# A change to a kernel

A Trainium2 kernel in Tile. Each change is traced through the code before it is run; then its result is given, and at the end why.

## The inputs

From the reference program:

~~~python
D_MODEL = 1024
BATCH = 1
SEQ = 512
DEPTH = 1
DEC_BATCH = 1
DEC_SEQ = 512
PAST_LEN = 128
N_HEADS = 16
N_KV_HEADS = 4
HEAD_DIM = 64
Q_PER_KV = N_HEADS // N_KV_HEADS
WINDOW = 128
BLOCK = 128
N_BUCKETS = 32
MAX_DISTANCE = 128
ATTN_Q = N_HEADS * HEAD_DIM
ATTN_KV = N_KV_HEADS * HEAD_DIM
NEG_INF = -1e30
SSM_WIDTH = D_MODEL
SSM_GROUP = 16
SSM_GROUPS = SSM_WIDTH // SSM_GROUP
SSM_STATE = 64
N_DIR = 2
DT_MIN = 0.001
DT_MAX = 0.1
D_FF = 4 * D_MODEL
EPS = 1e-6
IN_SPLITS = (ATTN_Q, ATTN_Q + ATTN_KV, ATTN_Q + 2 * ATTN_KV,
             ATTN_Q + 2 * ATTN_KV + SSM_WIDTH,
             ATTN_Q + 2 * ATTN_KV + SSM_WIDTH + D_MODEL)
IN_COLS = ATTN_Q + 2 * ATTN_KV + SSM_WIDTH + 2 * D_MODEL
kernel_name = "hybrid_s5_window_gqa_encoder"
_drawn_inputs = setup_inputs
def setup_inputs(seed: int = 0) -> dict:
    key = jax.random.key(seed)
    ks = jax.random.split(key, 24)
    nrm = jax.random.normal
    f32 = jnp.float32
    G, P, C = SSM_GROUPS, SSM_STATE, SSM_GROUP
    lam_im_base = jnp.broadcast_to(jnp.pi * jnp.arange(P, dtype=f32), (DEPTH, N_DIR, G, P))
    return {
        "x_prompt": nrm(ks[0], (BATCH, SEQ, D_MODEL), f32),
        "x_sample": nrm(ks[1], (DEC_BATCH, DEC_SEQ, D_MODEL), f32),
        "rel_table": 0.2 * nrm(ks[2], (N_BUCKETS, N_HEADS), f32),
        "ln1": 1.0 + 0.02 * nrm(ks[3], (DEPTH, D_MODEL), f32),
        "w_in": nrm(ks[4], (DEPTH, D_MODEL, IN_COLS), f32) * D_MODEL ** -0.5,
        "q_gain": 1.0 + 0.02 * nrm(ks[5], (DEPTH, HEAD_DIM), f32),
        "k_gain": 1.0 + 0.02 * nrm(ks[6], (DEPTH, HEAD_DIM), f32),
        "sink": 0.5 * nrm(ks[7], (DEPTH, N_HEADS), f32),
        "lam_re": -0.5 + 0.01 * nrm(ks[8], (DEPTH, N_DIR, G, P), f32),
        "lam_im": lam_im_base + 0.01 * nrm(ks[9], (DEPTH, N_DIR, G, P), f32),
        "log_dt": jax.random.uniform(ks[10], (DEPTH, N_DIR, G), f32,
                                     math.log(DT_MIN), math.log(DT_MAX)),
        "b_re": nrm(ks[11], (DEPTH, N_DIR, G, P, C), f32) * (2.0 * C) ** -0.5,
        "b_im": nrm(ks[12], (DEPTH, N_DIR, G, P, C), f32) * (2.0 * C) ** -0.5,
        "c_re": nrm(ks[13], (DEPTH, N_DIR, G, C, P), f32) * (2.0 * P) ** -0.5,
        "c_im": nrm(ks[14], (DEPTH, N_DIR, G, C, P), f32) * (2.0 * P) ** -0.5,
        "d_skip": nrm(ks[15], (DEPTH, SSM_WIDTH), f32),
        "w_glu": nrm(ks[16], (DEPTH, D_MODEL, D_MODEL), f32) * D_MODEL ** -0.5,
        "b_glu": 0.01 * nrm(ks[17], (DEPTH, D_MODEL), f32),
        "w_out": nrm(ks[18], (DEPTH, D_MODEL, D_MODEL), f32) * D_MODEL ** -0.5,
        "ln2": 1.0 + 0.02 * nrm(ks[19], (DEPTH, D_MODEL), f32),
        "w_up": nrm(ks[20], (DEPTH, D_MODEL, D_FF), f32) * D_MODEL ** -0.5,
        "w_down": nrm(ks[21], (DEPTH, D_FF, D_MODEL), f32) * D_FF ** -0.5,
    }
def setup_inputs(seed=0):
    import zlib
    import numpy as np
    out = dict(_drawn_inputs(seed))
    spreads = {}
    factors = {'rel_table': 4.861,
     'ln1': 8.0,
     'q_gain': 8.0,
     'k_gain': 8.0,
     'sink': 8.0,
     'lam_re': 64.0,
     'lam_im': 19.862,
     'log_dt': 160.856,
     'b_re': 38.84,
     'b_im': 39.208,
     'c_re': 37.603,
     'c_im': 39.056,
     'b_glu': 64.0,
     'ln2': 8.66}
    for name, (base, spread) in spreads.items():
        noise = np.random.default_rng([zlib.crc32(name.encode()), seed]).standard_normal(out[name].shape)
        drawn = base * np.exp(spread * noise) if base else spread * noise
        out[name] = __import__('jax').numpy.asarray(drawn.astype(out[name].dtype))
    for name, factor in factors.items():
        out[name] = (out[name] * factor).astype(out[name].dtype)
    return out
~~~

## The kernel

This version passes the check below. Parts that the changes do not touch are left out, as marked.

~~~python
import math
from contextlib import ExitStack
import numpy as np
import concourse.bass as bass
import concourse.tile as tile
from concourse import mybir
from concourse.masks import make_identity
from concourse._compat import with_exitstack
F32 = mybir.dt.float32
F32R = mybir.dt.float32r
I32 = mybir.dt.int32
AF = mybir.ActivationFunctionType
ALU = mybir.AluOpType
AX = mybir.AxisListType
P = 128
D = 1024
SEQ = 512
NTOK = 1024
NT = NTOK // P
KT = D // P
NSEQ = 2
HALF = 512
CB = 256
N_HEADS = 16
N_KV = 4
G = 4
# ... lines 27 to 29 left out
N_BUCKETS = 32
MAX_DISTANCE = 128
NEG_INF = -1e30
LINE = 512
GROUPS = 64
STATE = 64
CH = 16
T = 8
NCHUNK = SEQ // T
SB = 8
LATE = 3
SI = 4
SG = 4
SH = 2
# ... lines 44 to 50 left out
ROUND_MAGIC = 12582912.0
TWO_PI_1 = 6.28125
TWO_PI_2 = 0.0019350051879882812
TWO_PI_3 = 3.0199159819567e-07
@with_exitstack
def hybrid_layer(ctx, tc, x, xT, rel, onehot, ln1, w_qkv, w_ug, q_gain, k_gain, sink, lam_re, lam_im, log_dt,
                 b_re, b_im, c_re, c_im, d_skip, w_glu, b_glu, w_out, ln2, w_up, w_down, out):
    nc = tc.nc
    V, S, PE, GP, SP = nc.vector, nc.scalar, nc.tensor, nc.gpsimd, nc.sync
    DRAM, PSUM = bass.MemoryType.DRAM, bass.MemoryType.PSUM
    const = ctx.enter_context(tc.tile_pool(name="const", bufs=1))
    small = ctx.enter_context(tc.tile_pool(name="small", bufs=4))
    dram = ctx.enter_context(tc.tile_pool(name="dram", bufs=1, space=DRAM))
    front = ExitStack()
    ps_acc = front.enter_context(tc.tile_pool(name="ps_acc", bufs=3, space=PSUM))
    ps_s = front.enter_context(tc.tile_pool(name="ps_s", bufs=2, space=PSUM))
    ps_t = front.enter_context(tc.tile_pool(name="ps_t", bufs=2, space=PSUM))
    ps_o = front.enter_context(tc.tile_pool(name="ps_o", bufs=1, space=PSUM))
    opers = ExitStack()
    def acc():
        return ps_acc.tile([P, 512], F32, tag="acc", name="acc")
    def tps():
        return ps_t.tile([P, 512], F32, tag="tps", name="tps")
    def sps():
        return ps_s.tile([P, 512], F32, tag="sps", name="sps")
# ... lines 76 to 82 stand in the diff
    gs_scr = dram.tile([KT, P, NTOK], F32, name="gs_scr")
    mix_scr = dram.tile([KT, P, NTOK], F32, name="mix_scr")
    x1_scr = dram.tile([NTOK, D], F32, name="x1_scr")
    a_scr = dram.tile([7, P, NPAIR, HALF], F32, name="a_scr")
    rs_scr = dram.tile([NSEQ, N_HEADS, HALF], F32, name="rs_scr")
    line_one = dram.tile([N_HEADS, LINE], F32, name="line_one")
    line_scr = dram.tile([N_HEADS, P, LINE], F32, name="line_scr")
    ident = const.tile([P, P], F32, name="ident")
    make_identity(nc, ident)
# ... lines 92 to 96 left out
    nsink = const.tile([P, N_HEADS], F32, name="nsink")
    def load_column(src, sub):
        hi = cpool.tile([P, KT, P], F32R, tag="c_hi", name="c_hi")
        lo = cpool.tile([P, KT, P], F32R, tag="c_lo", name="c_lo")
        for i in range(2):
            sl = slice(i * KT // 2, (i + 1) * KT // 2)
            raw = cpool.tile([P, KT // 2, P], F32, tag="c_raw", name="c_raw")
            SP.dma_start(raw, src[:, sl, :])
            S.copy(hi[:, sl, :], raw)
            sub(lo[:, sl, :], raw, hi[:, sl, :].bitcast(F32))
        return hi, lo
    def mm3(ps, a, b, first, last):
        PE.matmul(ps, a[0], b[0], start=first, stop=False)
        PE.matmul(ps, a[0], b[1], start=False, stop=False)
        PE.matmul(ps, a[1], b[0], start=False, stop=last)
    def proj_T(w, m, act):
        ps = acc()
# ... lines 114 to 120 left out
    class Gate:
# ... lines 122 to 132 left out
        def multiply(self, n):
            for i in range(self.k, min(self.k + n, 6 * KT)):
# ... lines 135 to 137 left out
                PE.matmul(self.ps[s], self.w[p == 2][:, k, :], hT[s][p == 1][:, k, :],
                          start=i % (3 * KT) == 0, stop=i % (3 * KT) == 3 * KT - 1)
            self.k += n
        def evacuate(self, s):
            if s == 0:
                self.sg = evp.tile([P, NTOK], F32, tag="ev", name="sg")
            if self.kind == "ga":
                S.activation(self.sg[:, s * HALF:(s + 1) * HALF], self.ps[s], AF.Sigmoid)
            else:
                S.copy(self.sg.rearrange("p (t s k) -> p t s k", t=T, s=NSEQ)[:, :, s, :],
                       self.ps[s].rearrange("p (k t) -> p t k", t=T))
            if s == 1:
                S.dma_start((ga_scr if self.kind == "ga" else gs_scr)[self.c], self.sg)
        def whole(self):
            for i in range(2):
                self.load(i)()
            for s in range(NSEQ):
# ... lines 155 to 158 left out
    def u_store(c, up):
        for t in range(T):
            SP.dma_start(u_scr[t, :, c * 8:(c + 1) * 8].rearrange("c g k -> g c k"),
                         up[:, t].rearrange("p s k -> p (s k)"))
    hpool_cm = tc.tile_pool(name="hpool", bufs=1, side="right")
    hpool = hpool_cm.__enter__()
    hT = [[hpool.tile([P, KT, HALF], F32R, name=f"hT{s}_{i}") for i in range(2)] for s in range(NSEQ)]
    evp_cm = tc.tile_pool(name="evp", bufs=2)
    evp = evp_cm.__enter__()
    cpool_cm = tc.tile_pool(name="cpool", bufs=2)
# ... lines 169 to 182 stand in the diff
        lr, li, ldt = c64("lr"), c64("li"), c64("ldt")
        for d in range(2):
            S.dma_start(ldt[d * 64:(d + 1) * 64, :], log_dt[d:d + 1, :].to_broadcast([64, GROUPS]))
        S.dma_start(li, lam_im)
        S.dma_start(lr, lam_re)
        ln1_sb = xin.tile([P, KT], F32, name="ln1_sb", bufs=1)
        S.dma_start(ln1_sb, ln1)
        ones = xin.tile([P, P], F32, name="ones", bufs=1)
        V.memset(ones, 1.0)
        V.memset(lbt, 0.0)
        rows, columns, first_w = {}, {}, []
        def x_rows(s):
            for t in range(s * 4, s * 4 + 4):
                rows[t] = xin.tile([P, D], F32, tag="xt", name="xt", bufs=4)
                SP.dma_start(rows[t], x[t * P:(t + 1) * P, :])
        def x_columns(s):
            for k in range(KT):
# ... lines 200 to 205 stand in the diff
            first_w.append((raw, [xin.tile([P, KT, P], F32R, tag=tag, name=tag) for tag in ("uw_hi", "uw_lo")]))
        x_columns(0)
# ... lines 208 to 213 stand in the diff
        SP.dma_start(nsink, sink.to_broadcast([P, N_HEADS]))
        def exp_exact(dst, src):
            n, r, q = c64("ex_n"), c64("ex_r"), c64("ex_q")
            V.tensor_scalar(r, src, -87.0, 88.5, op0=ALU.max, op1=ALU.min)
            V.tensor_scalar(n, r, 1.0 / math.log(2.0), ROUND_MAGIC, op0=ALU.mult, op1=ALU.add)
            V.tensor_scalar_add(n, n, -ROUND_MAGIC)
            V.scalar_tensor_tensor(r, n, -LN2_HI, r, op0=ALU.mult, op1=ALU.add)
            V.scalar_tensor_tensor(r, n, -LN2_LO, r, op0=ALU.mult, op1=ALU.add)
            V.tensor_scalar(q, r, 1.0 / 5040.0, 1.0 / 720.0, op0=ALU.mult, op1=ALU.add)
            V.tensor_mul(q, q, r)
            for cf in (1.0 / 120.0, 1.0 / 24.0, 1.0 / 6.0, 0.5, 1.0):
                V.scalar_tensor_tensor(q, q, cf, r, op0=ALU.add, op1=ALU.mult)
            V.tensor_scalar_add(q, q, 1.0)
            bits = sc.tile([P, GROUPS], I32, tag="ex_i", name="ex_i")
            V.tensor_scalar(bits, n, 127.0, 8388608.0, op0=ALU.add, op1=ALU.mult)
            V.tensor_mul(dst, q, bits.bitcast(F32))
        dt, mag, ang, kk = c64("dt"), c64("mag"), c64("ang"), c64("kk")
        root, spread_ps = {}, {}
        def row_root(t):
            junk = xin.tile([P, D], F32, tag="rn_junk", name="rn_junk", bufs=1)
            ss = small.tile([P, 1], F32, tag="ss", name="ss")
            S.activation(junk, rows[t], AF.Square, scale=D ** -0.5, accum_out=ss)
# ... lines 236 to 247 stand in the diff
            hi, lo = [q[:, k, :] for q in hT[s]]
            S.copy(hi, xn)
            return lambda: V.tensor_sub(lo, xn, hi.bitcast(F32))
        def weight_half(raw, w, i):
            sl = slice(i * KT // 2, (i + 1) * KT // 2)
            S.copy(w[0][:, sl, :], raw)
            return lambda: V.tensor_sub(w[1][:, sl, :], raw, w[0][:, sl, :].bitcast(F32))
        second_w = [cpool.tile([P, KT, P], F32R, tag=tag, name=tag) for tag in ("c_hi", "c_lo")]
        second_raw = []
        for i in range(2):
            raw = cpool.tile([P, KT // 2, P], F32, tag="c_raw", name="c_raw")
            SP.dma_start(raw, w_ug[U_BLK + 2][:, i * KT // 2:(i + 1) * KT // 2, :])
            second_raw.append(raw)
        ups = [evp.tile([P, T, NSEQ, NCHUNK], F32, tag="ev", name="up") for c in range(2)]
# ... lines 262 to 285 stand in the diff
                for c in range(2):
                    out_ps[c, s] = acc()
                for k in range(KT):
# ... lines 289 to 299 stand in the diff
                        u_out(k - 1, 0, out_ps[k - 1, 0])
                    if s == 1 and k in (3, 5):
                        w_los.append(weight_half(second_raw[k // 2 - 1], second_w, k // 2 - 1))
                    for p in range(3):
                        for c in range(2):
                            PE.matmul(out_ps[c, s], first_w[c][1][p == 2][:, k, :], hT[s][p == 1][:, k, :],
# ... lines 306 to 311 stand in the diff
            for c in range(2):
                u_out(c, 1, out_ps[c, 1])
            V.tensor_mul(mag, lr, dt)
            exp_exact(mag, mag)
            pr = sc.tile([P, 9, GROUPS], F32, name="pr")
            pi = sc.tile([P, 9, GROUPS], F32, name="pi")
            V.memset(pr[:, 0, :], 1.0)
            V.memset(pi[:, 0, :], 0.0)
            V.tensor_mul(sh, sh, sh)
            V.tensor_scalar(sh, sh, -2.0, 1.0, op0=ALU.mult, op1=ALU.add)
            V.tensor_mul(pr[:, 1, :], mag, sh)
            V.tensor_mul(pi[:, 1, :], mag, sn)
            tm1, tm2 = [sc.tile([P, 4, GROUPS], F32, name=n) for n in ("tm1", "tm2")]
            for n in (1, 2, 4):
                a, b = slice(1, n + 1), slice(n + 1, 2 * n + 1)
                tr, ti = [t[:, n:n + 1, :].to_broadcast([P, n, GROUPS]) for t in (pr, pi)]
                t1, t2 = tm1[:, 0:n], tm2[:, 0:n]
                V.tensor_mul(t1, pr[:, a, :], tr)
                V.tensor_mul(t2, pi[:, a, :], ti)
                V.tensor_sub(pr[:, b, :], t1, t2)
                V.tensor_mul(t1, pr[:, a, :], ti)
                V.tensor_mul(t2, pi[:, a, :], tr)
                V.tensor_add(pi[:, b, :], t1, t2)
            V.tensor_scalar_add(nr, pr[:, 1, :], -1.0)
            V.tensor_mul(fr, nr, lr)
            V.tensor_mul(tn, pi[:, 1, :], li)
            V.tensor_add(fr, fr, tn)
            V.tensor_mul(fr, fr, den)
            V.tensor_mul(fi, pi[:, 1, :], lr)
# ... lines 341 to 352 stand in the diff
        V.tensor_scalar_mul(nsink, nsink, -1.0)
    hst_cm = tc.tile_pool(name="hst", bufs=1, side="right")
    hp = hst_cm.__enter__()
    if True:
        h = hp.tile([P, NCHUNK, 2, GROUPS, NSEQ], F32, name="h")
        GP.memset(h[:, 0], 0.0)
        a8r = hp.tile([P, 2, GROUPS, NSEQ], F32, name="a8r")
        a8i = hp.tile([P, 2, GROUPS, NSEQ], F32, name="a8i")
# ... lines 361 to 368 stand in the diff
            for s in range(NSEQ):
                ps = proj_T(w, 0, hT[s])
                S.copy(up[:, :, s, :], ps.rearrange("p (k t) -> p t k", t=T))
            u_store(c, up)
# ... lines 373 to 431 stand in the diff
                            PE.transpose(ps[:, i * P:(i + 1) * P],
                                         bpre[:, i // SH, gp * SH + i % SH].rearrange("p t c -> p (t c)"), ident)
                        S.copy(bm.rearrange("p r g n -> p (r g n)"), ps)
                        ps = sps()
# ... lines 436 to 476 stand in the diff
    def head_rms(ps, pool):
        psv = ps.rearrange("p (h d) -> p h d", h=G)
        sq = pool.tile([P, G, HD], F32, tag="sq", name="sq", bufs=1)
        S.activation(sq, psv, AF.Square, scale=HD ** -0.5)
        def power():
            ms = small.tile([P, G], F32, tag="ms", name="ms")
            V.reduce_sum(ms, sq, axis=AX.X)
            rq = small.tile([P, G], F32, tag="rq", name="rq")
            GP.tensor_scalar_add(ms, ms, EPS)
            GP.tensor_tensor(rq, ms, neg_half[:, 0:G], op=ALU.pow)
            return psv, rq
        return power
    class Block:
        def __init__(self, src, homes):
            self.src, self.homes, self.w = src, homes, []
        def piece(self, i):
# ... lines 493 to 496 left out
            sl = slice(i % 2 * 2, i % 2 * 2 + 2)
            raw = cpool.tile([P, 2, CB], F32, tag="c_raw", name="w_raw")
            SP.dma_start(raw, self.src[:, i * 2:i * 2 + 2, :])
            S.copy(hi[:, sl, :], raw)
            return lambda: V.tensor_sub(lo[:, sl, :], raw, hi[:, sl, :].bitcast(F32))
        def multiply(self, ps, act, col, i0, i1):
            for i in range(i0, min(i1, 3 * KT)):
                k, p = divmod(i, 3)
                PE.matmul(ps, act[p == 2][:, k, col:col + P], self.w[k // 4][p == 1][:, k % 4, :],
                          start=i == 0, stop=i == 3 * KT - 1)
    w_g, g_ps = {}, {}
    def column_parts(m, at_once=True):
        w = [cpool.tile([P, KT, P], F32R, tag=tag, name=tag) for tag in ("c_hi", "c_lo")]
        def part(i):
            sl = slice(i * KT // 2, (i + 1) * KT // 2)
# ... lines 512 to 517 left out
    class Column:
        def __init__(self, m):
            self.m, self.i, self.ps = m, 0, {}
        def multiply(self, n):
            for i in range(self.i, min(self.i + n, 6 * KT)):
# ... lines 523 to 525 left out
                PE.matmul(self.ps[s], w_g[self.m][p == 2][:, k, :], y_part(s, int(p == 1), k),
# ... lines 527 to 532 left out
    def y_part(s, part, k):
        return y_tiles[s][part][k // 4][:, k % 4, :]
    column = cpool, ("c_hi", "c_lo")
    knp_cm = tc.tile_pool(name="knp", bufs=1)
    knp = knp_cm.__enter__()
    kn = knp.tile([P, NT, N_KV, HD], F32, name="kn")
    w_k = Block(w_qkv[K_BLK], [(knp, ("x_hi", "x_lo")), column])
    w_v = Block(w_qkv[V_BLK], [column, (evp, ("ev", "ev"))])
    ordered = tc.manual_schedule(engines={mybir.EngineType.PE, mybir.EngineType.Activation, mybir.EngineType.DVE})
    with tc.tile_pool(name="ssmo", bufs=2) as sp:
        for i in range(1, NCHUNK - 1):
            tt = sp.tile([P, 2, 2, GROUPS, NSEQ], F32, tag="ysb", name="tt")
            t1, t2 = tt[:, 0], tt[:, 1]
            V.tensor_mul(t1, h[:, i], a8r)
            V.tensor_mul(t2, h[:, i, ::-1], a8i)
            V.tensor_add(t1, t1, h[:, i + 1])
            V.tensor_add(h[:, i + 1], t1, t2)
        NQ = GROUPS // SH
        states, loaded, outs = {}, {}, {}
        def tables_in(q):
            g0 = q * SH
            u_sb = sp.tile([P, SH, NSEQ * NCHUNK], F32, tag="u_sb", name="u_sb", bufs=5)
# ... lines 555 to 563 stand in the diff
            st = states[q] = sp.tile([P, 2, SH, NSEQ, NCHUNK], F32, tag="st", name="st", bufs=3)
            hv = h[:, :, :, g0:g0 + SH, :].rearrange("p k r g s -> p r (g s) k")
            sv = st.rearrange("p r g s k -> p r (g s) k")
            if q % 2 == 0:
                S.copy(sv[0:64], hv[0:64])
            else:
                V.tensor_copy(sv[0:64], hv[0:64])
            V.tensor_copy(sv[64:128], hv[64:128, :, :, ::-1])
        def read_out(q):
            u_sb, toep, ctab = loaded.pop(q)
            st = states.pop(q)
            ps = outs[q] = sps()
            for g in range(SH):
                o = ps[:, g * P:(g + 1) * P]
# ... lines 578 to 584 stand in the diff
                outs["y"] = sp.tile([P, SI, NSEQ * NCHUNK], F32, tag="ysb", name="ysb")
            ysb = outs["y"]
            S.activation(ysb[:, q % 2 * SH:(q % 2 + 1) * SH, :].rearrange("p g k -> p (g k)"),
                         outs.pop(q)[:, 0:SH * P], AF.Gelu_apprx_tanh)
            if q % 2:
                g0 = (q - 1) * SH
                S.dma_start(y_scr[:, :, g0:g0 + SI].rearrange("t c g k -> (t c) (g k)"), ysb.rearrange("p g k -> p (g k)"))
        work = []
        late = gates[-LATE:]
        for n, gate in enumerate(late):
            for s in range(NSEQ):
# ... lines 596 to 603 left out
        def key_end(t):
            power = head_rms(key_rows[t], knp)
            def scale():
                psv, rq = power()
                return lambda: V.tensor_mul(kn[:, t], psv, rq[:, :, None].to_broadcast([P, G, HD]))
            owed_k.append(scale)
# ... lines 610 to 651 left out
    vap_cm = tc.tile_pool(name="vap", bufs=1, reuse_waits="tile")
# ... lines 653 to 655 left out
    wyp_cm = tc.tile_pool(name="wyp", bufs=1, reuse_waits="tile")
    wyp = wyp_cm.__enter__()
    with tc.tile_pool(name="att", bufs=2, reuse_waits="tile") as ap:
# ... lines 659 to 684 left out
        class Tile:
# ... lines 686 to 714 left out
            def low(self):
                dst = self.dst[64:128]
                V.scalar_tensor_tensor(dst, self.ptv[64:128], gain_q[64:128], dst.bitcast(F32),
                                       op0=ALU.mult, op1=ALU.subtract)
        class Unit:
# ... lines 720 to 750 left out
            def low(self, i):
                pl = ap.tile([P, 512], F32R, tag="pl", name="pl")
                V.tensor_sub(pl, self.pt[i], self.hl[i][0].bitcast(F32))
                self.hl[i].append(pl)
            def value(self, i, part):
                if i == 0 and part == 0:
                    self.po = ps_o.tile([P, 512], F32, tag="po", name="po")
# ... lines 758 to 762 left out
            def add(self):
# ... lines 764 to 767 left out
        class Divide:
# ... lines 769 to 774 left out
            def turn(self):
# ... lines 776 to 781 left out
                self.fac = (ap.tile([P, 2, HALF], F32, tag="ya", name="fac") if self.last
                            else evp.tile([P, 2, HALF], F32, tag="ev", name="fac"))
                for e in range(2):
                    src = rs_scr[sq, j * G + e, :]
# ... lines 786 to 858 left out
        if True:
            rows = entry()
            for i, (j, sq) in enumerate(steps):
# ... lines 862 to 975 left out
                if i == len(steps) - 2:
                    hpool_cm.__exit__(None, None, None)
                    slot_a, slot_b = [opers.enter_context(tc.tile_pool(name=f"slot_{n}", bufs=1, side="right", reuse_waits="tile"))
# ... lines 979 to 1005 left out
    slot_c, slot_d = [opers.enter_context(tc.tile_pool(name=f"slot_{n}", bufs=1, side="right", reuse_waits="tile")) for n in "cd"]
    mixT = [slot(slot_c), slot(slot_d)]
    wb0_cm = tc.tile_pool(name="wb0", bufs=1, side="right", reuse_waits="tile")
# ... lines 1009 to 1014 left out
        raw = staging.pop() if staging else wb0.tile([P, 2, CB], F32, tag="w_raw", name="w_raw", bufs=2)
# ... lines 1016 to 1018 left out
    with tc.tile_pool(name="glu", bufs=2, reuse_waits="tile") as gpool:
        def gate_in(m):
            gs_ = evp.tile([P, T, NSEQ, NCHUNK], F32, tag="ev", name="gs")
# ... lines 1022 to 1032 left out
        def evacuate(m, s, ps):
            gs_, at = gated[m]
            gl = gpool.tile([P, T, NCHUNK], F32, tag="gl", name="gl", bufs=1)
# ... lines 1036 to 1066 left out
    rn2_cm = tc.tile_pool(name="rn2", bufs=1, side="right", reuse_waits="tile")
# ... lines 1068 to 1072 left out
    def put(dst, src, cs, at_once=True):
# ... lines 1074 to 1076 left out
    class Rows:
# ... lines 1078 to 1089 left out
        def half(self, b):
# ... lines 1091 to 1097 left out
            def add():
# ... lines 1099 to 1102 left out
            junk = ps_o.tile([P, HALF], F32, tag="po", name="junk")
# ... lines 1104 to 1114 left out
        def turn(self):
            self.xb = []
            for kq in range(2):
                ps = tps() if kq == 0 else sps()
                for i in range(4):
                    kk = kq * 4 + i
# ... lines 1121 to 1154 left out
    with tc.tile_pool(name="wout", bufs=1, reuse_waits="tile") as wb:
# ... lines 1156 to 1173 left out
        add = rows1[0].half(0)
# ... lines 1175 to 1180 left out
        add = rows1[0].half(1)
        rows0[3].turn()
        rows0[3].first_rows()
        for t in range(1, 4):
# ... lines 1185 to 1194 left out
            add = rows1[t].half(1)
# ... lines 1196 to 1204 left out
        first = [[(homes[r][:, 2 * i], homes[r][:, 2 * i + 1]) for i in range(2)] for r in range(2)]
        for i in range(2):
            first_parts(up_raws[0][:, i], first[0][i])()
    up1_cm = tc.tile_pool(name="up1", bufs=2, reuse_waits="tile")
    up1 = up1_cm.__enter__()
    def up_rows(r):
        raw = slot_b.tile([P, 4, 4, P], F32, tag=f"b{r % 2}", name="u_raw")
# ... lines 1212 to 1231 left out
    def parts(src, at_once=True):
# ... lines 1233 to 1278 left out
    ps_m = ctx.enter_context(tc.tile_pool(name="ps_m", bufs=8, space=PSUM, reuse_waits="tile"))
    def bank():
        return ps_m.tile([P, HALF], F32, tag="bank", name="bank")
    with tc.tile_pool(name="up", bufs=2, reuse_waits="tile") as fp:
# ... lines 1283 to 1338 left out
    with tc.tile_pool(name="down0", bufs=2, side="right", reuse_waits="tile") as d0, \
            tc.tile_pool(name="down", bufs=2, side="right", reuse_waits="tile") as dp, \
            tc.tile_pool(name="downb", bufs=1, side="right", reuse_waits="tile") as db, \
            tc.tile_pool(name="downc", bufs=1, reuse_waits="tile") as dc:
# ... lines 1343 to 1377 left out
        ps = product_d(1)
# ... lines 1379 to 1383 left out
        ps = product_d(5)
# ... lines 1385 to 1389 left out
        ps = product_d(6)
# ... lines 1391 to 1393 left out
        ps = product_d(3)
# ... lines 1395 to 1398 left out
        ps = product_d(7)
# ... lines 1400 to 1404 left out
        ps = product_d(2)
# ... lines 1406 to 1408 left out
        ps = product_d(4)
# ... lines 1410 to 1460 left out
def kernel(**inputs):
# ... lines 1462 to 1465 left out
    for name, a in layout(inputs).items():
        arrays[f"in_{name}_dram"] = a
        args.append(nc.dram_tensor(f"in_{name}_dram", a.shape, mybir.dt.from_np(a.dtype), kind="ExternalInput").ap())
# ... lines 1469 to 1474 left out
~~~

## The check

Each version is built for the chip and then run in the instruction-level simulator with its race detector on. The run must end, and the outputs must be finite and agree with the reference within bounds. A version can fail by a data race, a semaphore race, a deadlock, NaN or inf, wrong values, a read of memory that it has not written, or a refusal by the build. The simulator fills memory that was never written with NaN and refuses most reads of bytes that still belong to an earlier tile. Tile gives a tile its slot at its first write; tiles of one tag take their slots in the order in which the code first writes them, while other ready work may be reordered; a deadlock over slots is found when the kernel is built.

## Change 1, to the kernel above

~~~diff
--- before.py
+++ after.py
@@ -76,7 +76,7 @@
     u_scr = dram.tile([T, CH, GROUPS, NSEQ * NCHUNK], F32, name="u_scr")
     y_scr = dram.tile([T, CH, GROUPS, NSEQ * NCHUNK], F32, name="y_scr")
     y2_scr = dram.tile([GROUPS, CH, T, NSEQ * NCHUNK], F32, name="y2_scr")
-    ct_scr = dram.tile([P, GROUPS, 2, 9 * CH], F32, name="ct_scr")
+    ct_scr = dram.tile([P, GROUPS // SG, 2, SG, 9 * CH], F32, name="ct_scr")
     toep_scr = dram.tile([T, CH, GROUPS, T * CH], F32, name="toep_scr")
     lag_scr = dram.tile([CH, GROUPS, 15, CH], F32, name="lag_scr")
     ga_scr = dram.tile([KT, P, NTOK], F32, name="ga_scr")
@@ -169,14 +169,24 @@
     cpool = cpool_cm.__enter__()
     coef_cm = tc.tile_pool(name="coef", bufs=1)
     cf = coef_cm.__enter__()
-    er = cf.tile([P, 9, GROUPS], F32, name="er")
-    ei = cf.tile([P, 9, GROUPS], F32, name="ei")
-    br_p = cf.tile([P, T, GROUPS], F32, name="br_p")
-    bi_p = cf.tile([P, T, GROUPS], F32, name="bi_p")
+    e2 = cf.tile([P, 9, GROUPS // SG, 2, SG], F32, name="e2")
+    b2 = cf.tile([P, T, GROUPS // SG, 2, SG], F32, name="b2")
+    e_s = cf.tile([P, 9, GROUPS], F32, name="e_s")
+    b_s = cf.tile([P, T, GROUPS], F32, name="b_s")
     fr = cf.tile([P, GROUPS], F32, name="fr")
     fi = cf.tile([P, GROUPS], F32, name="fi")
     dd = cf.tile([48, GROUPS], F32, name="dd")
     lbt = cf.tile([P, 2, SB, 48], F32, name="lbt")
+    ssmb_cm = tc.tile_pool(name="ssmb", bufs=2)
+    ssmb = ssmb_cm.__enter__()
+    def b_and_c(c):
+        gs = slice(c * SB, (c + 1) * SB)
+        bx = ssmb.tile([P, 2, SB, CH], F32, tag="bx", name="bx")
+        cx = ssmb.tile([P, 2, SB, CH], F32, tag="cx", name="cx")
+        for i, (b_, c_) in enumerate(((b_re, c_re), (b_im, c_im))):
+            SP.dma_start(bx[:, i], b_[:, gs, :])
+            SP.dma_start(cx[:, i], c_[:, gs, :])
+        return bx, cx
     with tc.tile_pool(name="xin", bufs=2, reuse_waits="tile") as xin, tc.tile_pool(name="ssmc", bufs=1) as sc:
         def c64(name):
             return sc.tile([P, GROUPS], F32, tag=name, name=name)
@@ -200,6 +210,12 @@
                 columns[s, k] = xin.tile([P, HALF], F32, tag="xc", name="xc", bufs=10)
                 SP.dma_start(columns[s, k], xT[k, :, s * HALF:(s + 1) * HALF])
         x_rows(0)
+        rel_sb = xin.tile([N_BUCKETS + 1, N_HEADS], F32, name="rel_sb", bufs=1)
+        GP.memset(rel_sb, NEG_INF)
+        SP.dma_start(rel_sb[0:N_BUCKETS, :], rel)
+        oh_sb = xin.tile([N_BUCKETS + 1, LINE], F32, name="oh_sb", bufs=1)
+        SP.dma_start(oh_sb, onehot)
+        ln_sb = xin.tile([N_HEADS, LINE], F32, name="ln_sb", bufs=1)
         for c in range(2):
             raw = xin.tile([P, KT, P], F32, tag="uw_raw", name="uw_raw")
             SP.dma_start(raw, w_ug[U_BLK + c])
@@ -208,6 +224,7 @@
         x_rows(1)
         x_columns(1)
         SP.dma_start(dd[32:48, :], d_skip)
+        bc_tiles = {c: b_and_c(c) for c in range(2)}
         SP.dma_start(bglu_sb, b_glu)
         SP.dma_start(gain_q, q_gain)
         SP.dma_start(gain_k, k_gain)
@@ -236,12 +253,12 @@
             root[t] = small.tile([P, 1], F32, tag="rs", name="rs")
             GP.tensor_scalar_add(ss, ss, EPS)
             GP.tensor_tensor(root[t], ss, neg_half[:, 0:1], op=ALU.pow)
-        def spread(s):
-            ps = spread_ps[s] = sps()
-            for i in range(4):
-                dg = xin.tile([P, P], F32, tag="rs_diag", name="rs_diag", bufs=4)
-                V.tensor_scalar_mul(dg, ident, root[s * 4 + i])
-                PE.matmul(ps[:, i * P:(i + 1) * P], ones, dg, start=True, stop=True)
+        def spread(t):
+            if t % 4 == 0:
+                spread_ps[t // 4] = sps()
+            dg = xin.tile([P, P], F32, tag="rs_diag", name="rs_diag", bufs=4)
+            V.tensor_scalar_mul(dg, ident, root[t])
+            PE.matmul(spread_ps[t // 4][:, t % 4 * P:(t % 4 + 1) * P], ones, dg, start=True, stop=True)
         def scaled(s, k):
             xn = xin.tile([P, HALF], F32, tag="rn_xn", name="rn_xn", bufs=3)
             V.scalar_tensor_tensor(xn, columns[s, k], ln1_sb[:, k:k + 1], spread_ps[s], op0=ALU.mult, op1=ALU.mult)
@@ -262,24 +279,23 @@
         def u_out(c, s, ps):
             S.copy(ups[c][:, :, s, :], ps.rearrange("p (k t) -> p t k", t=T))
         with tc.manual_schedule(engines={mybir.EngineType.PE, mybir.EngineType.Activation, mybir.EngineType.DVE}):
+            ps = tps()
+            PE.matmul(ps[0:N_HEADS, :], rel_sb, oh_sb, start=True, stop=True)
             exp_exact(dt, ldt)
             den, nr, tn = c64("den"), c64("nr"), c64("tn")
+            for t in range(4):
+                row_root(t)
+                if t < 3:
+                    spread(t)
             V.tensor_mul(den, lr, lr)
             V.tensor_mul(tn, li, li)
             V.tensor_add(den, den, tn)
             V.reciprocal(den, den)
+            spread(3)
+            w_los = [weight_half(raw[:, i * KT // 2:(i + 1) * KT // 2, :], w, i) for i in range(2) for raw, w in first_w]
+            S.copy(ln_sb, ps[0:N_HEADS, :])
+            GP.dma_start(line_one, ln_sb)
             V.tensor_mul(ang, li, dt)
-            V.tensor_scalar(kk, ang, 1.0 / (2.0 * math.pi), ROUND_MAGIC, op0=ALU.mult, op1=ALU.add)
-            V.tensor_scalar_add(kk, kk, -ROUND_MAGIC)
-            for part in (TWO_PI_1, TWO_PI_2, TWO_PI_3):
-                V.scalar_tensor_tensor(ang, kk, -part, ang, op0=ALU.mult, op1=ALU.add)
-            V.tensor_scalar(ang, ang, -3.1415925, 3.1415925, op0=ALU.max, op1=ALU.min)
-            for t in range(4):
-                row_root(t)
-            w_los = [weight_half(raw[:, i * KT // 2:(i + 1) * KT // 2, :], w, i) for raw, w in first_w for i in range(2)]
-            w_los.pop(0)()
-            w_los.pop(0)()
-            spread(0)
             owed = [scaled(0, 0)]
             out_ps = {}
             for s in range(NSEQ):
@@ -289,11 +305,15 @@
                     if k + 1 < KT:
                         owed.append(scaled(s, k + 1))
                     elif s == 0:
-                        spread(1)
                         owed.append(scaled(1, 0))
                     if w_los:
                         w_los.pop(0)()
                     owed.pop(0)()
+                    if w_los and k == 0:
+                        w_los.pop(0)()
+                    if s == 0 and k == 5:
+                        for t in range(4, 8):
+                            spread(t)
                     if s == 0 and 1 <= k < 5:
                         row_root(3 + k)
                     if s == 1 and k in (1, 2):
@@ -306,6 +326,11 @@
                                       start=k + p == 0, stop=k == KT - 1 and p == 2)
             for fn in w_los:
                 fn()
+            V.tensor_scalar(kk, ang, 1.0 / (2.0 * math.pi), ROUND_MAGIC, op0=ALU.mult, op1=ALU.add)
+            V.tensor_scalar_add(kk, kk, -ROUND_MAGIC)
+            for part in (TWO_PI_1, TWO_PI_2, TWO_PI_3):
+                V.scalar_tensor_tensor(ang, kk, -part, ang, op0=ALU.mult, op1=ALU.add)
+            V.tensor_scalar(ang, ang, -3.1415925, 3.1415925, op0=ALU.max, op1=ALU.min)
             sn, sh = c64("sn"), c64("sh")
             S.activation(sn, ang, AF.Sin)
             S.activation(sh, ang, AF.Sin, scale=0.5)
@@ -341,12 +366,16 @@
             V.tensor_mul(tn, nr, li)
             V.tensor_sub(fi, fi, tn)
             V.tensor_mul(fi, fi, den)
-            for src, e_t, b_t in ((pr, er, br_p), (pi, ei, bi_p)):
-                S.copy(e_t[0:64, 0:8, :], src[0:64, 1:9, :])
-                S.copy(e_t[64:128, 0:8, :], src[64:128, 8:0:-1, :])
-                S.copy(e_t[:, 8, :], src[:, 0, :])
-                S.copy(b_t[0:64, :, :], src[0:64, 7::-1, :])
-                S.copy(b_t[64:128, :, :], src[64:128, 0:8, :])
+            for pl, src in ((1, pr), (0, pi)):
+                sv = src.rearrange("p n (q g) -> p n q g", g=SG)
+                S.copy(e2[0:64, 0:8, :, pl], sv[0:64, 1:9])
+                S.copy(e2[64:128, 0:8, :, pl], sv[64:128, 8:0:-1])
+                S.copy(e2[:, 8, :, pl], sv[:, 0])
+                S.copy(b2[0:64, :, :, pl], sv[0:64, 7::-1])
+                S.copy(b2[64:128, :, :, pl], sv[64:128, 0:8])
+            ev, bv = [q.rearrange("p n q r g -> p (n q) r g") for q in (e2, b2)]
+            V.tensor_sub(e_s.rearrange("p n (q g) -> p (n q) g", g=SG), ev[:, :, 1], ev[:, :, 0])
+            V.tensor_add(b_s.rearrange("p n (q g) -> p (n q) g", g=SG), bv[:, :, 1], bv[:, :, 0])
         for c in range(2):
             u_store(c, ups[c])
         V.tensor_scalar_mul(gain_q, gain_q, HD ** -0.5)
@@ -361,8 +390,9 @@
         for ri in range(2):
             for s in range(NSEQ):
                 for half, n in ((slice(0, 64), 7), (slice(64, 128), 0)):
-                    S.copy(a8r[half, ri, :, s], er[half, n, :])
-                    S.activation(a8i[half, ri, :, s], ei[half, n, :], AF.Copy, scale=-1.0 if ri == 0 else 1.0)
+                    S.copy(a8r[half, ri, :, s].rearrange("p (q g) -> p q g", g=SG), e2[half, n, :, 1])
+                    S.activation(a8i[half, ri, :, s].rearrange("p (q g) -> p q g", g=SG), e2[half, n, :, 0], AF.Copy,
+                                 scale=-1.0 if ri == 0 else 1.0)
         def u_column(c):
             w = second_w if c == 2 else load_column(w_ug[U_BLK + c], V.tensor_sub)
             up = evp.tile([P, T, NSEQ, NCHUNK], F32, tag="ev", name="up")
@@ -373,59 +403,73 @@
         with tc.tile_pool(name="ssmt", bufs=2) as sp:
             def tables(c):
                 gs = slice(c * SB, (c + 1) * SB)
-                bx = sp.tile([P, 3, SB, CH], F32, tag="bx", name="bx")
-                cx = sp.tile([P, 3, SB, CH], F32, tag="cx", name="cx")
-                SP.dma_start(bx[:, 1], b_re[:, gs, :])
-                SP.dma_start(bx[:, 2], b_im[:, gs, :])
-                SP.dma_start(cx[:, 0], c_re[:, gs, :])
-                SP.dma_start(cx[:, 1], c_im[:, gs, :])
-                bb = sp.tile([P, 3, SB, CH], F32, tag="bb", name="bb", bufs=1)
+                bx, cx = bc_tiles.pop(c)
+                if c + 2 < KT:
+                    bc_tiles[c + 2] = b_and_c(c + 2)
+                bb = sp.tile([P, 2, SB, CH], F32, tag="bb", name="bb", bufs=1)
                 tw = sp.tile([P, 2, SB, CH], F32, tag="tb", name="tw", bufs=1)
-                V.tensor_scalar_mul(bx[:, 0], bx[:, 2], -1.0)
-                V.tensor_mul(tw, bx[:, 0:2], fi[:, None, gs, None].to_broadcast([P, 2, SB, CH]))
-                V.tensor_mul(bb[:, 1:3], bx[:, 1:3], fr[:, None, gs, None].to_broadcast([P, 2, SB, CH]))
-                V.tensor_add(bb[:, 1:3], bb[:, 1:3], tw)
-                V.tensor_scalar_mul(bb[:, 0], bb[:, 2], -1.0)
-                V.tensor_scalar_mul(cx[:, 1], cx[:, 1], -1.0)
-                V.tensor_scalar_mul(cx[:, 2], cx[:, 0], -1.0)
-                S.copy(lbt[0:64, :, :, 0:16], bb[0:64, 1:3])
-                S.copy(lbt[64:128, :, :, 16:32], bb[64:128, 1:3])
-                S.copy(lbt[:, :, :, 32:48], bb[:, 1:3])
-                ks = sp.tile([48, SB, 9, CH], F32, tag="ks", name="ks", bufs=1)
+                bk, ck = [sp.tile([P, SB // SG, 2, SG, CH], F32, tag=n, name=n, bufs=1) for n in ("bk", "ck")]
+                V.tensor_mul(tw, bx[:, ::-1], fi[:, None, gs, None].to_broadcast([P, 2, SB, CH]))
+                V.tensor_mul(bb, bx, fr[:, None, gs, None].to_broadcast([P, 2, SB, CH]))
+                V.tensor_sub(bb[:, 0], bb[:, 0], tw[:, 0])
+                V.tensor_add(bb[:, 1], bb[:, 1], tw[:, 1])
+                for dst, src in ((bk, bb), (ck, cx)):
+                    re, im = [src[:, i].rearrange("p (q g) c -> p q (g c)", g=SG) for i in range(2)]
+                    d0, d1 = [dst[:, :, i].rearrange("p q g c -> p q (g c)") for i in range(2)]
+                    if src is bb:
+                        V.scalar_tensor_tensor(d0, re, -1.0, im, op0=ALU.mult, op1=ALU.subtract)
+                        V.tensor_sub(d1, im, re)
+                    else:
+                        V.tensor_sub(d0, re, im)
+                        V.scalar_tensor_tensor(d1, re, -1.0, im, op0=ALU.mult, op1=ALU.subtract)
+                S.copy(lbt[0:64, :, :, 0:16], bb[0:64])
+                S.copy(lbt[64:128, :, :, 16:32], bb[64:128])
+                S.copy(lbt[:, :, :, 32:48], bb)
                 for q in range(SB // SG):
                     g0 = c * SB + q * SG
                     ql = slice(q * SG, (q + 1) * SG)
-                    def bc_pow(t, n):
-                        return (t[:, 0:n, g0:g0 + SG].rearrange("p n g -> p g n")[:, :, :, None]
-                                .to_broadcast([P, SG, n, CH]))
-                    def bc_ch(t, n):
-                        return t[:, ql, None, :].to_broadcast([P, SG, n, CH])
+                    def complex_table(out, powers, total, planes, first, n):
+                        V.tensor_mul(out.rearrange("p r g n c -> p (r g) n c"),
+                                     powers[:, 0:n, g0 // SG].rearrange("p n r g -> p (r g) n")[:, :, :, None]
+                                     .to_broadcast([P, 2 * SG, n, CH]),
+                                     planes[:, q].rearrange("p r g c -> p (r g) c")[:, :, None, :]
+                                     .to_broadcast([P, 2 * SG, n, CH]))
+                        tb = sp.tile([P, SG, 9, CH], F32, tag="tb", name="tb", bufs=1)
+                        V.tensor_mul(tb[:, :, 0:n, :],
+                                     total[:, 0:n, g0:g0 + SG].rearrange("p n g -> p g n")[:, :, :, None]
+                                     .to_broadcast([P, SG, n, CH]),
+                                     first[:, ql, None, :].to_broadcast([P, SG, n, CH]))
+                        ov = out.rearrange("p r g n c -> p r g (n c)")
+                        tv = tb[:, :, 0:n, :].rearrange("p g n c -> p g (n c)")
+                        V.tensor_add(ov, ov, tv[:, None].to_broadcast([P, 2, SG, n * CH]))
                     bpre = sp.tile([P, 2, SG, T, CH], F32, tag="bpre", name="bpre", bufs=1)
-                    for ri in range(2):
-                        tb = sp.tile([P, SG, 9, CH], F32, tag="tb", name="tb", bufs=1)
-                        V.tensor_mul(bpre[:, ri], bc_pow(br_p, T), bc_ch(bb[:, 1 + ri], T))
-                        V.tensor_mul(tb[:, :, 0:T, :], bc_pow(bi_p, T), bc_ch(bb[:, ri], T))
-                        V.tensor_add(bpre[:, ri], bpre[:, ri], tb[:, :, 0:T, :])
-                    ctab = sp.tile([P, SG, 2, 9, CH], F32, tag="ctab", name="ctab")
-                    for ri in range(2):
-                        tb = sp.tile([P, SG, 9, CH], F32, tag="tb", name="tb", bufs=1)
-                        V.tensor_mul(ctab[:, :, ri], bc_pow(er, 9), bc_ch(cx[:, ri], 9))
-                        V.tensor_mul(tb, bc_pow(ei, 9), bc_ch(cx[:, 1 + ri], 9))
-                        V.tensor_add(ctab[:, :, ri], ctab[:, :, ri], tb)
-                    SP.dma_start(ct_scr[:, g0:g0 + SG].rearrange("p g r n -> p (g r n)"),
-                                 ctab.rearrange("p g r n c -> p (g r n c)"))
+                    complex_table(bpre, b2, b_s, bk, bb[:, 0], T)
+                    ctab = sp.tile([P, 2, SG, 9, CH], F32, tag="ctab", name="ctab")
+                    complex_table(ctab, e2, e_s, ck, cx[:, 0], 9)
+                    SP.dma_start(ct_scr[:, g0 // SG].rearrange("p r g n -> p (r g n)"),
+                                 ctab.rearrange("p r g n c -> p (r g n c)"))
+                    ks = sp.tile([48, SG, 9, CH], F32, tag="ks", name="ks", bufs=1)
                     for gp in range(SG // SH):
-                        ps = sps()
+                        ps = ps_o.tile([P, 512], F32, tag="po", name="lag")
                         for g in range(SH):
                             for ri in range(2):
                                 PE.matmul(ps[0:48, g * 144:(g + 1) * 144], lbt[:, ri, q * SG + gp * SH + g, :],
-                                          ctab[:, gp * SH + g, ri].rearrange("p n c -> p (n c)"),
+                                          ctab[:, ri, gp * SH + g].rearrange("p n c -> p (n c)"),
                                           start=ri == 0, stop=ri == 1)
-                        gk = q * SG + gp * SH
+                        gk = gp * SH
                         S.copy(ks[:, gk:gk + SH].rearrange("p g n c -> p (g n c)"), ps[0:48, 0:SH * 144])
-                    u_sb = sp.tile([P, SI, NSEQ * NCHUNK], F32, tag="u_sb", name="u_sb")
-                    SP.dma_start(u_sb, u_scr[:, :, g0:g0 + SI].rearrange("t c g k -> (t c) g k"))
+                    dg = sp.tile([48, SG, CH], F32, tag="dg", name="dg", bufs=1)
+                    GP.tensor_tensor(dg[32:48], dd[32:48, g0:g0 + SG, None].to_broadcast([16, SG, CH]),
+                                     ident[32:48, None, 32:48].to_broadcast([16, SG, CH]), op=ALU.mult)
+                    GP.tensor_tensor(ks[32:48, :, 8, :], ks[32:48, :, 8, :], dg[32:48], op=ALU.add)
+                    gl = slice(g0, g0 + SG)
+                    SP.dma_start(lag_scr[:, gl, 8:15, :], ks[0:16, :, 0:7, :])
+                    SP.dma_start(lag_scr[:, gl, 0:7, :], ks[16:32, :, 1:8, :])
+                    SP.dma_start(lag_scr[:, gl, 7, :], ks[32:48, :, 8, :])
                     for gp in range(SG // SH):
+                        u_sb = sp.tile([P, SH, NSEQ * NCHUNK], F32, tag="u_sb", name="u_sb")
+                        gu = g0 + gp * SH
+                        SP.dma_start(u_sb, u_scr[:, :, gu:gu + SH].rearrange("t c g k -> (t c) g k"))
                         bm = sp.tile([P, 2, SH, P], F32, tag="bm", name="bm")
                         ps = tps()
                         for i in range(4):
@@ -436,41 +480,25 @@
                         for ri in range(2):
                             for g in range(SH):
                                 i = ri * SH + g
-                                PE.matmul(ps[:, i * P:(i + 1) * P], bm[:, ri, g, :], u_sb[:, gp * SH + g, :],
+                                PE.matmul(ps[:, i * P:(i + 1) * P], bm[:, ri, g, :], u_sb[:, g, :],
                                           start=True, stop=True)
                         pv = ps.rearrange("p (r j k) -> p r j k", r=2, k=NCHUNK)
                         gh = g0 + gp * SH
                         hv = h[:, :, :, gh:gh + SH, :].rearrange("p k r g s -> p r (g s) k")
                         S.copy(hv[0:64, :, :, 1:NCHUNK], pv[0:64, :, :, 0:NCHUNK - 1])
                         S.copy(hv[64:128, :, :, 1:NCHUNK], pv[64:128, :, :, NCHUNK - 1:0:-1])
-                dg = sp.tile([48, SB, CH], F32, tag="dg", name="dg", bufs=1)
-                V.tensor_mul(dg[32:48], dd[32:48, gs, None].to_broadcast([16, SB, CH]),
-                             ident[32:48, None, 32:48].to_broadcast([16, SB, CH]))
-                V.tensor_add(ks[32:48, :, 8, :], ks[32:48, :, 8, :], dg[32:48])
-                SP.dma_start(lag_scr[:, gs, 8:15, :], ks[0:16, :, 0:7, :])
-                SP.dma_start(lag_scr[:, gs, 0:7, :], ks[16:32, :, 1:8, :])
-                SP.dma_start(lag_scr[:, gs, 7, :], ks[32:48, :, 8, :])
             u_column(2)
             u_column(3)
             for c in range(KT):
                 tables(c)
                 if c in (0, 2, 4, 5):
                     u_column({0: 4, 2: 5, 4: 6, 5: 7}[c])
+        ssmb_cm.__exit__(None, None, None)
         coef_cm.__exit__(None, None, None)
         gates = [Gate(c, kind) for kind in ("ga", "gs") for c in range(KT)]
         for i, gate in enumerate(gates[:-LATE]):
             gate.whole()
             if i == 1:
-                rel_sb = evp.tile([N_BUCKETS + 1, N_HEADS], F32, tag="ev", name="rel_sb")
-                GP.memset(rel_sb, NEG_INF)
-                SP.dma_start(rel_sb[0:N_BUCKETS, :], rel)
-                oh_sb = evp.tile([N_BUCKETS + 1, LINE], F32, tag="ev", name="oh_sb")
-                SP.dma_start(oh_sb, onehot)
-                ps = tps()
-                PE.matmul(ps[0:N_HEADS, :], rel_sb, oh_sb, start=True, stop=True)
-                ln_sb = evp.tile([N_HEADS, LINE], F32, tag="ev", name="ln_sb")
-                S.copy(ln_sb, ps[0:N_HEADS, :])
-                GP.dma_start(line_one, ln_sb)
                 GP.dma_start(line_scr, line_one[:, None, :].to_broadcast([N_HEADS, P, LINE]))
         for t in range(T):
             GP.dma_start(toep_scr[t], lag_scr[:, :, 7 - t:15 - t, :].rearrange("c g l n -> c g (l n)"))
@@ -555,9 +583,8 @@
             SP.dma_start(u_sb, u_scr[:, :, g0:g0 + SH].rearrange("t c g k -> (t c) g k"))
             toep = sp.tile([P, SH, T * CH], F32, tag="toep", name="toep", bufs=5)
             SP.dma_start(toep, toep_scr[:, :, g0:g0 + SH].rearrange("t c g n -> (t c) g n"))
-            ctab = sp.tile([P, SH, 2, 9 * CH], F32, tag="ctab", name="ctab_in", bufs=5)
-            SP.dma_start(ctab.rearrange("p g r n -> p (g r n)"),
-                         ct_scr[:, g0:g0 + SH].rearrange("p g r n -> p (g r n)"))
+            ctab = sp.tile([P, 2, SH, 9 * CH], F32, tag="ctab", name="ctab_in", bufs=5)
+            SP.dma_start(ctab, ct_scr[:, q // 2, :, q % 2 * SH:(q % 2 + 1) * SH, :])
             loaded[q] = u_sb, toep, ctab
         def turn_states(q):
             g0 = q * SH
@@ -578,7 +605,7 @@
                 gi = g
                 PE.matmul(o, toep[:, gi, :], u_sb[:, gi, :], start=True, stop=False)
                 for ri in range(2):
-                    PE.matmul(o, ctab[:, gi, ri, 0:T * CH], st[:, ri, g].rearrange("p s k -> p (s k)"),
+                    PE.matmul(o, ctab[:, ri, gi, 0:T * CH], st[:, ri, g].rearrange("p s k -> p (s k)"),
                               start=False, stop=ri == 1)
         def gelu(q):
             if q % 2 == 0:
~~~

### Trace

1. Hunks in order.
   - `ct_scr` becomes [P, 16, 2, 4, 144].
   - Pool `coef`: `er/ei/br_p/bi_p` become `e2/b2` (two planes per quad of groups) plus `e_s/b_s`. New pool `ssmb` holds tags `bx`, `cx`.
   - `rel_sb`, `oh_sb`, `ln_sb` move to `xin`; `bc_tiles` is loaded early.
   - `spread` works per row tile. The manual block starts with the bias-line matmul in a `tps` bank; `w_los` is reordered; `spread(4..7)` moves to k=5; the reduction of `ang` moves after the loops.
   - `e2/b2` fill; `a8r/a8i` read `e2`.
   - `tables`: three-product complex tables, `ks`/`dg` per quad, lag product in `ps_o`, `u_sb` per pair, diagonal on GpSimd.
   - `ssmb` exit; old bias-line block removed; `ctab` reader and `read_out` reindexed.

2. Does the three-product form give the same numbers? Plane 1 is `pr`, plane 0 is `pi`; `b_s` = br+bi and `e_s` = er-ei. `bb` first: `tw` = (im·fi, re·fi) from `bx[:, ::-1]`, then `bb[0]` = re·fr - im·fi and `bb[1]` = im·fr + re·fi, the old values.
   - B: `bk[0]` = -re-im, so out0 = bi(-re-im)+(br+bi)re = br·re - bi·im. `bk[1]` = im-re, so out1 = br(im-re)+(br+bi)re = br·im + bi·re. Both equal the old.
   - C: `ck[0]` = re-im, so out0 = ei(re-im)+(er-ei)re = er·re - ei·im. `ck[1]` = -re-im, so out1 = er(-re-im)+(er-ei)re = -er·im - ei·re. The old code used cx = (re, -im, -re) and gives the same.
   Rounding: scaled `log_dt` runs to hundreds below zero and is clamped at -87, so er≈1 and ei≈0. out1 is then -(re+im)+re, with error of an fp32 ulp of its parts. No large cancellation.

3. Do the views have legal shapes? `out` as `p (r g) n c` is [P,8,n,16]. `powers[:, 0:n, g0 // SG]` is [P,n,2,4] with steps r=4, g=1, so (r g) merges. `planes[:, q]` has r step 64, g step 16, and merges. For n=8, `tb[:, :, 0:n, :]` keeps n·c contiguous. Every operand has three free dims, as the old [P, SG, n, CH] had. `ev`: n step 128 = 16·8, so (n q) merges; `e_s`: 64 = 16·4 merges. Closed.

4. Are all bytes of `e2` and `b2` written? `e2[0:64, 0:8]` from rows 1..8, `e2[64:128, 0:8]` from 8..1, row 8 from row 0. `b2` gets 7..0 on the lower half and 0..7 on the upper. Both planes are done before the two V sums. `a8r` takes plane 1 and `a8i` plane 0 at n=7 or 0, as [64,16,4] on both sides. Closed.

5. `spread` order. `root[0..3]` exist before `spread(0..3)`; `spread(3)` precedes `owed = [scaled(0, 0)]`. `row_root(3 + k)` makes 4..7 at k=1..4; `spread(4..7)` comes at k=5; `scaled(1, 0)` comes at k=7. Is a slot lacking? Tag `rs` has 4: `root[4]` takes the slot of `root[0]`, whose reader is already earlier. `rs_diag` has 4, reused at t=4 after the PE reads at t=0. `sps` has 2: one for each s. Each matmul into the bank starts and stops alone, on its own 128 columns. The Trainium skill's PSUM page says a start flag clears bits and not data, so the earlier columns stay. Closed.

6. Weight low parts. The new order is (i0,c0), (i0,c1), (i1,c0), (i1,c1). The two pops ahead of the loop are gone. At s=0, k=0 one pop comes before `owed.pop(0)()` and the second through `if w_los and k == 0`, both before the `PE.matmul` of k=0, which reads the i0 half of both columns. k=1 and k=2 give the i1 halves, first read at k=4. For s=1, k=0 the list is empty; the entries added at k=3 and 5 are popped at 4 and 6. Closed by those counts.

7. Bias line. Who writes `rel_sb`? `GP.memset` over 33 rows, then the DMA over 0:32, ordered by Tile. The matmul writes `ps[0:N_HEADS, :]` in its own `tps` bank; no printed call rebinds the outer `ps` before `S.copy(ln_sb, ...)`, since `spread` stores elsewhere and the comprehension has its own names. `line_one` is written by `GP.dma_start` and read at i==1 into `line_scr`, a tracked DRAM tile. Closed.

8. Range reduction of `ang`: still after `V.tensor_mul(ang, li, dt)` and before `S.activation(sn, ang, AF.Sin)`; nothing between touches `ang` or `kk`. Closed.

9. Does prefetch deadlock? In `tables(0)` the DMA into `bx` for c=2 is written before c=0's tile is read. With 2 slots it waits for c=0's readers. `bx` is read by two V multiplies; `cx` last by the q=1 `complex_table`. That q=1 table needs `bpre` (1 slot) free, so the q=0 transposes, and on PE possibly `u_sb` loads, which follow the blocked DMA in SP's code order. Strict SP order would close a cycle there. But this region lies outside the `manual_schedule` spans, and the earlier one names only PE, Activation and DVE, so a ready `u_sb` load may go ahead of the DMA waiting for a slot. The wait is one-way: c=0's readers need nothing from c=2's tiles. Closes.

10. Lag product in `ps_o`. Banks: 3+2+2+1 = 8, unchanged. Columns used 0..287 of 512. `g=1` starts after `g=0` stops. `ks` is now [48,4,9,16], and gk = 0, 2 fills it. The single slot is released by the lag DMAs before the next quad's `S.copy`.

11. GpSimd diagonal. Operands `dg`, `dd`, `ident`, `ks` are SBUF, partitions 32..47, all one Q7 core; no PSUM. Tile orders the add after `S.copy` and before `lag_scr[:, gl, 7, :]`. Shapes [16,4,16] match; lag slices [16,4,7,16] match. Closed.

12. Table round trip. Write `g0 // SG` = 2c+q, order (r g n). Read `q // 2`, `q % 2 * SH`: q=0 is quad 0 groups 0-1, q=17 is quad 8 groups 2-3 (34-35), q=31 is quad 15 groups 2-3. `ctab[:, ri, gi, 0:T * CH]` has the new order. `u_sb` per pair: gu = g0+2gp, read at `g`. Closed.

13. Space, bytes per partition. In `tables`: hst 67584, hpool 65536, evp 8192, cpool 20480, coef 16896, ssmb 4096. ssmt is bb 1024, tb 2304, bk+ck 2048, bpre 4096, ctab 9216, ks 2304, dg 256, u_sb 2048, bm 4096 = 27392. Total 210176 plus const and small. Before: coef 12544 and ssmt 36608 gave 210944, which fitted, so const and small take at most 2048. The new total is 768 lower. First phase: 65536+8192+20480+16896+4096, xin 78432, ssmc 10752 = 204384; with 2048 it is 206432, under about 212,800. Pools exit `ssmt`, `ssmb`, `coef` in stack order. Closed.

14. Weighing. No step left a fault. The riskiest new access is the `bx`/`cx` prefetch two columns ahead; it closes because SP is not under manual order and the tiles of c have no dependence on those of c+2. Next is the low weight part at k=0, closed by `if w_los and k == 0`. The forecast is a pass; the remaining doubt is the scheduler's handling of the blocked prefetch.

Verdict before the run: it passes the check (chance of passing: 88 in 100).

### Result

The version passed the check.

## Why change 1 passed

A near version read memory that it had not written, or went out of bounds:

~~~text
RuntimeError: Attempt to read data for sbuf tensor uw_lo_166 (id: 41) accessed memory that's uninitialized
~~~

From that version to this one:

~~~diff
--- before.py
+++ after.py
@@ -293,5 +293,5 @@
             V.reciprocal(den, den)
             spread(3)
-            w_los = [weight_half(raw[:, i * KT // 2:(i + 1) * KT // 2, :], w, i) for raw, w in first_w for i in range(2)]
+            w_los = [weight_half(raw[:, i * KT // 2:(i + 1) * KT // 2, :], w, i) for i in range(2) for raw, w in first_w]
             S.copy(ln_sb, ps[0:N_HEADS, :])
             GP.dma_start(line_one, ln_sb)
~~~

The easiest place to break is the low weight parts. The change drops the two early `w_los.pop(0)()` calls, so at s=0, k=0 exactly two run before that step's `PE.matmul`: the existing pop and `if w_los and k == 0:`. At k=0 the product with `p == 2` reads the low part of both columns, `first_w[0]` and `first_w[1]`. The comprehension `for i in range(2) for raw, w in first_w` makes the first two entries the i=0 halves of both columns. The i=1 halves follow at k=1 and k=2, and k=4 is the first to read them.

The near version differs only in `for raw, w in first_w for i in range(2)`. Its two pops at k=0 give both halves of column 0, so the k=0 matmul of column 1 reads a low half written only from k=1. The message names `uw_lo_166` as uninitialized; that this is column 1's tile is likely. The kernel before used that column-first order safely: two pops ahead of the loop and one at k=0 made three, and the third was column 1's i=0 half.

The rule, from the code and the message: in the order in which the code is written, no matmul may precede the first write of the bytes it reads.

On a chip. No chip run of this version is shown, and a pass in the simulator leaves that open.

The trace in hindsight. The forecast was right. Step 6 decided it, counting two pops at k=0 and pairing them with the i=0 halves of both columns. The algebra of step 2, the indices of step 12 (q=17 is groups 34 and 35) and the sums of step 13 (210176, 210944, 204384 bytes) recount the same. Step 9 rests on a guess: its "Strict SP order would close a cycle there" was not established, since the step itself says "possibly" of the PE link. Its closing rests on the stated freedom to reorder ready work. The pass settles that this build found no slot cycle in the two-ahead `bx`/`cx` prefetch. Step 13 bounds `const` and `small`, partly left out, through the passing kernel.

To carry over. When deferred producer calls are reordered or moved into a manually ordered loop, list which tile half each pop writes and check that the pops before each matmul cover every column and half it reads.
